# A change to a kernel

A Trainium2 kernel in raw Bass. Each change is traced through the code before it is run; then its result is given, and at the end why.

## The inputs

From the reference program:

~~~python
D_MODEL = 1024
BATCH = 1
SEQ = 1024
DEPTH = 1
CHUNK = 64
Q_BLOCK = 128
EPS = 1e-6
NEG_INF = -1e30
MLA_HEADS = 4
MLA_NOPE = 128
MLA_ROPE = 64
MLA_V = 128
Q_LORA = 256
KV_LORA = 128
ROPE_THETA = 10000.0
RWKV_HEADS = 8
RWKV_HD = 64
RWKV_W = RWKV_HEADS * RWKV_HD
DECAY_LORA = 64
AAA_LORA = 64
GATE_LORA = 128
LNX_EPS = 64e-5
MLA_OUT = MLA_HEADS * MLA_V
MIX_W = MLA_OUT + RWKV_W
MLA_IN = Q_LORA + KV_LORA + MLA_ROPE
RWKV_IN = 3 * RWKV_W + DECAY_LORA + AAA_LORA + GATE_LORA
IN_COLS = MLA_IN + RWKV_IN
MEM_TOKENS = 256
XA_HEADS = 4
XA_HD = D_MODEL // XA_HEADS
PEER_HEADS = 8
N_KEYS = 128
N_EXPERTS = N_KEYS * N_KEYS
PEER_TOPK = 16
PEER_QDIM = 256
PEER_HALF = PEER_QDIM // 2
TOKEN_BLOCK = 128
kernel_name = "hybrid_mla_rwkv7_peer_block"
~~~

The reference program's inputs, by name, type and shape:

~~~text
x: float32 [1, 1024, 1024]
mem: float32 [1, 256, 1024]
positions: int32 [1, 1024]
norm_mix_g: float32 [1, 1024]
w_in: float32 [1, 1024, 2240]
shift_mu: float32 [1, 1792]
q_norm_g: float32 [1, 256]
kv_norm_g: float32 [1, 128]
w_uq: float32 [1, 256, 768]
w_ukv: float32 [1, 128, 1024]
rw_w0: float32 [1, 512]
rw_w_up: float32 [1, 64, 512]
rw_a0: float32 [1, 512]
rw_a_up: float32 [1, 64, 512]
rw_g_up: float32 [1, 128, 512]
rw_k_k: float32 [1, 512]
rw_k_a: float32 [1, 512]
rw_r_k: float32 [1, 8, 64]
rw_lnx_w: float32 [1, 512]
rw_lnx_b: float32 [1, 512]
w_out: float32 [1, 1024, 1024]
norm_xa_g: float32 [1, 1024]
norm_mem_g: float32 [1, 1024]
xa_wq: float32 [1, 1024, 1024]
xa_wk: float32 [1, 1024, 1024]
xa_wv: float32 [1, 1024, 1024]
xa_wo: float32 [1, 1024, 1024]
norm_ffn_g: float32 [1, 1024]
peer_wq: float32 [1, 1024, 2048]
peer_keys: float32 [1, 8, 2, 128, 128]
expert_u: float32 [1, 16384, 1024]
expert_v: float32 [1, 16384, 1024]
final_norm_g: float32 [1024]
~~~

## The kernel

This version passes the check below. Parts that the changes do not touch are left out, as marked.

~~~python
from contextlib import ExitStack
import concourse.bass as bass
import numpy as np
from concourse import mybir
F32 = mybir.dt.float32
F32R = mybir.dt.float32r
I32 = mybir.dt.int32
U32 = mybir.dt.uint32
ALU = mybir.AluOpType
ACT = mybir.ActivationFunctionType
AX = mybir.AxisListType
P = 128
D = 1024
T = 1024
KC = D // P
NT = T // P
HALF = 512
EPS = 1e-6
MLA_HEADS = 4
ROPE = 64
Q_LORA = 256
KV_LORA = 128
RW = 512
PAIRS = 4
# ... lines 25 to 31 left out
CQ, CKV, RT, KT, VT, GT, KRWD, AD, NF = 0, 2, 3, 7, 11, 15, 16, 17, 18
# ... lines 33 to 40 left out
class Stage:
# ... lines 42 to 45 left out
    def __exit__(self, *e):
        done = self.stack.__exit__(*e)
# ... lines 48 to 51 left out
    def sb(self, name, shape, dt=F32):
        return self.stack.enter_context(self.nc.sbuf_tensor(f"{self.name}_{name}", shape, dt))
    def psum(self, name, shape, dt=F32):
        return self.stack.enter_context(self.nc.psum_tensor(f"{self.name}_{name}", shape, dt))
    def sem(self, name):
        self.sems.append(self.nc.alloc_semaphore(f"{self.name}_{name}"))
        return self.sems[-1]
    def block(self):
        return self.stack.enter_context(self.nc.Block())
def col(consts, name, i=0, rows=P):
# ... lines 62 to 66 left out
def build_constants(nc, consts, cols_d):
    with Stage(nc, "const") as st:
        loaded, made = st.sem("loaded"), st.sem("made")
        block = st.block()
        @block.sync
        def _(sp):
            sp.dma_start(consts["cols"][:, :], cols_d).then_inc(loaded, 16)
            sp.wait_ge(loaded, 16)
        @block.gpsimd
        def _(pool):
# ... lines 77 to 79 left out
            nc.gpsimd.memset(consts["ident"][:, :], 0.0).then_inc(made, 1)
            pool.wait_ge(made, 2)
            nc.gpsimd.affine_select(out=consts["ident"][:, :], in_=consts["ident"][:, :], compare_op=ALU.not_equal,
                                    fill=1.0, base=0, pattern=[[-1, P]], channel_multiplier=1).then_inc(made, 1)
# ... lines 84 to 91 left out
            nc.gpsimd.affine_select(out=rot[:, 0:32], in_=rot[:, 0:32], compare_op=ALU.not_equal, fill=-1.0,
                                    base=-32, pattern=[[-1, 32]], channel_multiplier=1)
            nc.gpsimd.affine_select(out=rot[:, 32:64], in_=rot[:, 32:64], compare_op=ALU.not_equal, fill=1.0,
                                    base=0, pattern=[[-1, 32]], channel_multiplier=1).then_inc(made, 1)
# ... lines 96 to 104 left out
            for i in (0, 1, 3):
                pool.wait_ge(made, n)
                nc.gpsimd.affine_select(out=m4[:, i, :], in_=m4[:, i, :], compare_op=ALU.is_ge, fill=0.0,
                                        base=-1 if i % 2 == 0 else 0, pattern=[[1, P]],
                                        channel_multiplier=-1).then_inc(made, 1)
# ... lines 110 to 113 left out
            nc.gpsimd.affine_select(out=low[:, :], in_=low[:, :], compare_op=ALU.is_ge, fill=0.0, base=-1,
                                    pattern=[[-1, P]], channel_multiplier=1).then_inc(made, 1)
# ... lines 116 to 120 left out
            for l in range(6):
# ... lines 122 to 126 left out
                nc.gpsimd.affine_select(out=v[:, :, 0:b], in_=v[:, :, 0:b], compare_op=ALU.is_ge, fill=0.0,
                                        base=-b, pattern=[[-2 * b, P // (2 * b)], [0, b]],
                                        channel_multiplier=1).then_inc(made, 1)
                n += 1
                pool.wait_ge(made, n)
                nc.gpsimd.affine_select(out=v[:, :, 0:b], in_=v[:, :, 0:b], compare_op=ALU.is_ge, fill=0.0,
                                        base=2 * b - 1, pattern=[[2 * b, P // (2 * b)], [0, b]],
                                        channel_multiplier=-1).then_inc(made, 1)
# ... lines 135 to 141 stand in the diff
            n += 2
            pool.wait_ge(made, n)
            nc.gpsimd.memset(sm[:, :].rearrange("p (c t) -> p c t", t=CH)[:, :, 0:1], 0.0).then_inc(made, 1)
def norm_stage(nc, consts, name, src, gain, dst, width, load=None):
    halves = [(a, min(HALF, width - a)) for a in range(0, width, HALF)]
    with Stage(nc, name) as st:
# ... lines 148 to 150 left out
        loaded, sq_ready, sq_used = st.sem("loaded"), st.sem("sq_ready"), st.sem("sq_used")
# ... lines 152 to 154 left out
        def _(sp):
            if load is not None:
                for kc in range(KC):
                    sp.dma_start(src[:, kc, :], load[kc]).then_inc(loaded, 16)
        @block.scalar
        def _(act):
            for kc in range(KC):
                if load is not None:
                    act.wait_ge(loaded, 16 * KC)
# ... lines 164 to 167 left out
            for i, (a, w) in enumerate(halves):
                nc.scalar.activation(std[:, a:a + w], sums[i][:, 0:w], ACT.Sqrt, bias=consts["eps"][:, 0:1],
                                     scale=1.0 / D).then_inc(std_ready, 1)
# ... lines 171 to 175 left out
                    last = nc.tensor.matmul(sums[i][:, 0:w], consts["ones"][:, :], sq[:, kc % 2, a:a + w],
                                            start=(kc == 0), stop=(kc == KC - 1))
                last.then_inc(sq_used, 1)
        @block.vector
        def _(dve):
            if load is not None:
                dve.wait_ge(loaded, 16 * KC)
# ... lines 183 to 188 left out
class SplitInput:
    def __init__(self, nc, st, consts, src, gain=None, high=None, low=None, rstd=None):
        self.nc, self.consts, self.src, self.gain = nc, consts, src, gain
# ... lines 192 to 205 left out
    def highs(self, act, loaded=None):
        for kc in range(KC):
            if self.gain:
                act.wait_ge(self.scaled_ready, kc + 1)
            elif loaded is not None and kc == 0:
                act.wait_ge(loaded, 16)
            self.nc.scalar.activation(self.high[:, kc, :], self.part(kc), ACT.Copy).then_inc(self.high_ready, 1)
# ... lines 213 to 217 left out
    def std(self, act):
        act.wait_ge(self.sq_summed, KC // 2)
        self.nc.scalar.activation(self.rstd[:, :], self.sums[:, :, :].rearrange("p a t -> p (a t)"), ACT.Sqrt,
                                  bias=self.consts["eps"][:, 0:1], scale=1.0 / D).then_inc(self.std_ready, 1)
    def add_squares(self, pool):
        for m in range(KC // 2):
# ... lines 224 to 226 left out
            self.nc.gpsimd.tensor_tensor(self.acc[:, m % 2, :], self.sq[:, 0, :], self.sq[:, 1, :],
                                         ALU.add).then_inc(self.sq_added, 1)
# ... lines 229 to 231 left out
            last = self.nc.tensor.matmul(self.sums[:, h, :], self.consts["ones"][:, :],
                                         self.acc[:, m % 2, h * HALF:(h + 1) * HALF],
                                         start=(m == 0), stop=(m == KC // 2 - 1))
        last.then_inc(self.sq_summed, 1)
    def lows(self, dve, loaded=None):
        for kc in range(KC + 1 if self.gain else KC):
            if self.gain and kc < KC:
                if loaded is not None:
                    dve.wait_ge(loaded[kc], 16)
# ... lines 241 to 247 left out
            if k >= 0:
# ... lines 249 to 251 left out
                self.nc.vector.tensor_tensor(self.low[:, k, :], self.part(k), self.high[:, k, :].bitcast(F32),
                                             ALU.subtract).then_inc(self.low_ready, 1)
# ... lines 254 to 257 left out
class Projection:
# ... lines 259 to 272 left out
    def loads(self, sp, store=None):
# ... lines 274 to 280 left out
    def high(self, act, i, k):
        act.wait_ge(self.w_ready[i], k)
        self.nc.scalar.activation(self.wh[i][:, :], self.raw[i][:, :], ACT.Copy).then_inc(self.w_high, 1)
    def low(self, dve, i, tile):
        dve.wait_ge(self.w_high, tile + 1)
        self.nc.vector.tensor_tensor(self.wl[i][:, :], self.raw[i][:, :], self.wh[i][:, :].bitcast(F32),
                                     ALU.subtract).then_inc(self.w_low, 1)
# ... lines 288 to 293 left out
    def highs(self, act, after=None):
# ... lines 295 to 300 left out
    def first_lows(self, dve, loaded=None):
        dve.nop().then_inc(self.taken, 2)
# ... lines 303 to 318 left out
    def products(self, pe, after=None):
# ... lines 320 to 347 left out
def project_in_stage(nc, consts, x_d, xT, weights, feats_d):
    with Stage(nc, "pin") as st:
# ... lines 350 to 354 left out
        stored, loaded = [st.sem(f"stored{i}") for i in range(2)], [st.sem(f"loaded{kc}") for kc in range(KC)]
# ... lines 356 to 407 left out
def mla_prepare_stage(nc, consts, feats, feats_d, positions, cos, sin, krope):
    with Stage(nc, "mprep") as st:
# ... lines 410 to 418 left out
        loaded, sq_ready, sums_ready = st.sem("loaded"), st.sem("sq_ready"), st.sem("sums_ready")
# ... lines 420 to 428 left out
        def _(act):
# ... lines 430 to 433 left out
            nc.scalar.activation(std[:, 0, :], sums[:, 0:2, :], ACT.Sqrt, bias=consts["eps"][:, 0:1],
                                 scale=1.0 / Q_LORA).then_inc(std_ready, 1)
            nc.scalar.activation(std[:, 1, :], sums[:, 2:4, :], ACT.Sqrt, bias=consts["eps"][:, 0:1],
                                 scale=1.0 / KV_LORA).then_inc(std_ready, 1)
# ... lines 438 to 449 left out
                    last = nc.tensor.matmul(sums[:, (f // 2) * 2 + h, :], consts["ones"][:, :],
                                            sq[:, f, h * HALF:(h + 1) * HALF], start=(f != 1), stop=(f != 0))
# ... lines 452 to 474 left out
            nc.vector.tensor_scalar(ang[:, :], ang[:, :], col(consts, "inv", 0, ROPE), None, ALU.mult)
# ... lines 476 to 491 left out
def mla_stage(nc, consts, feats, cos, sin, krope, mix, w_q, w_kv, gates_d):
    scale = float((P + ROPE) ** -0.5)
# ... lines 494 to 496 left out
    before = [sum(groups[:i]) for i in range(NT + 1)]
    with Stage(nc, "mla") as st:
# ... lines 499 to 518 left out
        def _(pool):
            nc.gpsimd.memset(zeros[:, :], 0.0).then_inc(zeros_ready, 1)
            pool.wait_ge(zeros_ready, 1)
            with pool.Fori(0, NK) as j:
                pool.dma_start(gates_d[bass.ds(j, 1)].rearrange("a p t -> (a p) t"), zeros[:, :]).then_inc(cleared, 16)
            pool.wait_ge(cleared, 16 * NK)
        @block.sync
        def _(sp):
            sp.dma_start(wq[:, :, :], w_q[0]).then_inc(w_ready, 16)
            sp.dma_start(wkv[:, :], w_kv[0]).then_inc(w_ready, 16)
            with sp.Fori(1, MLA_HEADS) as h:
                sp.wait_ge(x_full, h * fills + (5 - fills))
                sp.dma_start(wq[:, :, :], w_q[bass.ds(h, 1)].rearrange("a p k c -> p (a k) c")).then_inc(w_ready, 16)
                sp.dma_start(wkv[:, :], w_kv[bass.ds(h, 1)].rearrange("a p c -> p (a c)")).then_inc(w_ready, 16)
# ... lines 533 to 597 left out
        def _(act):
# ... lines 599 to 604 left out
            nc.scalar.activation(rsum[:, 0:1], consts["ones"][:, 0:1], ACT.Copy).then_inc(x_taken, 1)
            nc.scalar.activation(rsum[:, 1:2], consts["ones"][:, 0:1], ACT.Copy).then_inc(pt_taken, 2)
            with act.Fori(0, MLA_HEADS) as h:
                act.wait_ge(x_full, h * fills + 1)
                act.wait_ge(rope_done, h + 1)
                nc.scalar.activation(qraw[:, :], x[0][0:ROPE, :, :].rearrange("p a b -> p (a b)"),
                                     ACT.Copy).then_inc(x_taken, 1)
                act.wait_ge(x_full, h * fills + 2)
                nc.scalar.activation(qn[:, :], x[1][:, :, :].rearrange("p a b -> p (a b)"),
                                     ACT.Copy).then_inc(x_taken, 1)
                act.wait_ge(x_full, h * fills + 4)
                nc.scalar.activation(kn[:, :], x[1][:, :, :].rearrange("p a b -> p (a b)"),
                                     ACT.Copy).then_inc(x_taken, 1)
                act.wait_ge(x_full, h * fills + 5)
                act.wait_ge(po_taken, h * NT + 2)
                nc.scalar.activation(v[:, :, :].rearrange("p a b -> p (a b)"),
                                     x[0][:, :, :].rearrange("p a b -> p (a b)"), ACT.Copy).then_inc(x_taken, 1)
                exps(h, 0)
                for i in range(NT):
                    for g in range(groups[i]):
# ... lines 625 to 629 left out
                        nc.scalar.activation(prT[i % 2][:, 4 * g:4 * g + m, :], pt[n % 2][:, 0:m, :],
                                             ACT.Copy).then_inc(pt_taken, 1)
# ... lines 632 to 634 left out
        def _(dve):
# ... lines 636 to 657 left out
            with dve.Fori(0, MLA_HEADS) as h:
# ... lines 659 to 664 left out
                nc.vector.tensor_tensor(qr[:, :], qr[:, :], qrot[:, :], ALU.add).then_inc(rope_done, 1)
# ... lines 666 to 673 left out
def rwkv_stage(nc, consts, feats_d, w_up_d, a_up_d, g_up_d, mix):
    decay = float(np.exp(-0.5))
    W = PAIRS * P
    with Stage(nc, "rwkv") as st:
        w_up, a_up, g_up = st.sb("w_up", [64, RW]), st.sb("a_up", [64, RW]), st.sb("g_up", [P, RW])
        rkv = st.sb("rkv", [P, 12, P])
        gd = st.sb("gd", [P, P])
        wad = st.sb("wad", [64, 2, P])
        def tile4(name, n=1):
            return st.sb(name, [P, PAIRS * n, P])
        sgw, al, gate, cum, prev, rem = (tile4(x) for x in ("sgw", "al", "gate", "cum", "prev", "rem"))
        w_t, w_inv, w_prev, w_rem = (tile4(x) for x in ("w_t", "w_inv", "w_prev", "w_rem"))
        kkr, sqk, nrm, kap, b, ta, k2 = (tile4(x) for x in ("kkr", "sqk", "nrm", "kap", "b", "ta", "k2"))
        ktrt = st.sb("ktrt", [P, PAIRS, 2, P])
        kh, bh, krm, brm, rk, bonus = (tile4(x) for x in ("kh", "bh", "krm", "brm", "rk", "bonus"))
        rhsU = st.sb("rhsU", [P, 2 * PAIRS, P])
        kr_t, br_t, v_t = (tile4(x) for x in ("kr_t", "br_t", "v_t"))
        gm = st.sb("gm", [P, 2 * PAIRS, 4, P])
# ... lines 692 to 699 stand in the diff
        q1 = tile4("q1")
        state = [tile4(f"state{c}") for c in range(2)]
        ysb, yc, sqy, std = (tile4(x) for x in ("ysb", "yc", "sqy", "std"))
        bank = [st.psum(f"bank{i}", [P, PAIRS, P]) for i in range(8)]
        rt_keep = tile4("rt_keep")
        per_tile = {}
        def sem(name, n):
            per_tile[name] = (st.sem(name), n)
            return name
        for name, n in (("loaded", 64), ("pre", 2), ("biased", 2), ("gated", 1), ("sig", 2), ("cums", 1), ("kk", 1),
# ... lines 710 to 721 stand in the diff
        def flat(x):
# ... lines 723 to 728 stand in the diff
            def wait(self, name, k):
                s, n = per_tile[name]
                self.eng.wait_ge(s, self.t * n + (self.ahead * n + k))
            def tokens(self):
                if isinstance(self.t, int):
                    return slice((self.t + self.ahead) * P, (self.t + self.ahead + 1) * P)
                return bass.ds(self.t * P + self.ahead * P, P)
        def each_tile(eng, prepare, matrices, solve):
            first = Tile(eng, 0)
            for step in range(7):
                prepare(first, step, None)
            matrices(first, None)
            with eng.Fori(0, NT - 1) as t:
                this, following = Tile(eng, t), Tile(eng, t, 1)
                solve(this, lambda step: prepare(following, step, this))
                matrices(following, this)
# ... lines 745 to 770 stand in the diff
                    inc(last, "pre")
                    for f in range(PAIRS):
                        last = nc.tensor.matmul(bank[7][:, f, :], a_up[:, f * P:(f + 1) * P], wad[:, 1, :],
                                                start=True, stop=True)
# ... lines 775 to 780 left out
            def matrices(w, before):
# ... lines 782 to 792 left out
                        last = nc.tensor.transpose(bank[6 + n % 2][:, f, :], src(f), consts["ident"][:, :])
# ... lines 794 to 798 left out
                if before:
                    before.wait("sqy", 1)
                    inc(nc.tensor.matmul(flat(bank[1]), consts["headones"][:, :], flat(sqy), start=True, stop=True),
                        "var")
# ... lines 803 to 813 stand in the diff
                    w.wait("trans_taken", 3 + e)
                    for f in range(PAIRS):
# ... lines 816 to 825 stand in the diff
                inc(nc.tensor.matmul(flat(bank[1]), consts["headones"][:, :], flat(rk), start=True, stop=True),
                    "bonus_mm")
                w.wait("masked", 8)
                for h in range(2 * PAIRS):
                    last = nc.tensor.matmul(bank[3][:, h // 2, 64 * (h % 2):64 * (h % 2) + 64], gm[:, h, 0, :],
                                            flat(v_t)[:, h * 64:(h + 1) * 64], start=True, stop=True)
                inc(last, "ux")
# ... lines 833 to 850 stand in the diff
                        w.wait("inv_t", 2 * (l - 1) + e + 1)
                        for f in range(PAIRS):
                            last = nc.tensor.matmul(bank[2 + e][:, f, :], yi[e][:, f, :], pe_s[e][:, f, :],
                                                    start=True, stop=True)
                            if l < 5:
# ... lines 856 to 861 stand in the diff
                        last = nc.tensor.matmul(bank[e][:, f, :], xi[e][:, f, :], rhsU[:, 2 * f + e, :],
                                                start=True, stop=True)
                    inc(last, "u_mm")
                w.wait("nu", 2)
                for c in range(2):
                    rows = slice(64 * c, 64 * c + 64)
# ... lines 868 to 879 left out
                for h in range(2 * PAIRS):
                    f, rows = h // 2, slice(64 * (h % 2), 64 * (h % 2) + 64)
                    last = nc.tensor.matmul(bank[4][rows, f, :], nu[:, 0, h, :], gm[:, h, 3, :], start=True, stop=True)
                inc(last, "q_mm")
                for h in range(2 * PAIRS):
                    f, rows = h // 2, slice(64 * (h % 2), 64 * (h % 2) + 64)
# ... lines 886 to 905 left out
            pe.wait_ge(w_loaded, 48)
# ... lines 907 to 913 left out
        def _(act):
            def prepare(w, step, before):
                if step == 0:
                    w.wait("loaded", 64)
# ... lines 918 to 934 left out
                if step == 5:
                    for out, x, sign in ((w_inv, cum, 1.0), (w_rem, rem, -1.0)):
                        inc(nc.scalar.activation(flat(out), flat(x), ACT.Exp, scale=sign * decay), "exps")
            def norm_squares(w):
                w.wait("yc", 1)
# ... lines 940 to 945 stand in the diff
                for n, dst in enumerate((rhsU[:, :, 0:64], kr_t, br_t, v_t)):
                    w.wait("trans", n + 1)
                    src = bank[6 + n % 2]
                    if n == 0:
                        last = nc.scalar.activation(dst, flat(src).rearrange("p (h c) -> p h c", c=64), ACT.Copy)
                    else:
                        last = nc.scalar.activation(flat(dst), flat(src), ACT.Copy)
                    inc(last, "trans_taken")
                    if n == 1 and before:
                        norm_squares(before)
                if before:
# ... lines 957 to 966 stand in the diff
            def solve(w, prepare_next):
                for l in range(1, 6):
                    for e in range(2):
                        w.wait("p_mm", 2 * (l - 1) + e + 1)
# ... lines 971 to 982 stand in the diff
            each_tile(act, prepare, matrices, solve)
            norm_squares(Tile(act, NT - 1))
            norm_std(Tile(act, NT - 1))
        @block.gpsimd
        def _(pool):
            def prepare(w, step, before):
                if step == 0:
                    w.wait("loaded", 64)
# ... lines 991 to 998 left out
            def norm(w):
                w.wait("rstd", 2)
                inc(nc.gpsimd.tensor_tensor(flat(yc), flat(yc), flat(std), ALU.mult), "normed")
                w.wait("normed", 1)
                inc(nc.gpsimd.tensor_tensor(yc[:, :, :], yc[:, :, :], cols_over(consts, "lnw", PAIRS, P), ALU.mult),
                    "normed")
                w.wait("normed", 2)
# ... lines 1006 to 1015 stand in the diff
                for c in range(2):
                    end = w_t[:, :, c * CH + CH - 1:c * CH + CH].broadcast_to([P, PAIRS, P])
                    inc(nc.gpsimd.tensor_tensor(diag[c][:, :, :], over_heads(consts["ident"][:, :]), end, ALU.mult),
# ... lines 1019 to 1034 stand in the diff
            def prepare(w, step, before):
                if step == 1:
                    w.wait("pre", 1)
                    inc(nc.vector.tensor_tensor(sgw[:, :, :], bank[6][:, :, :], cols_over(consts, "w0", PAIRS, P),
                                                ALU.add), "biased")
# ... lines 1040 to 1057 left out
                if step == 4:
                    w.wait("sqrt", 1)
                    nc.vector.tensor_scalar(flat(nrm), flat(nrm), 1e-12, None, ALU.max)
                    dve.drain()
                    nc.vector.reciprocal(flat(nrm), flat(nrm))
# ... lines 1063 to 1069 stand in the diff
                    nc.vector.tensor_tensor(ktrt[:, :, 0, :], kap[:, :, :], w_prev[:, :, :], ALU.mult)
                    inc(nc.vector.tensor_tensor(ktrt[:, :, 1, :], rkv[:, 0:4, :], w_t[:, :, :], ALU.mult), "ktrt")
                if step == 5:
                    dve.drain()
                    w.wait("exps", 4)
                    nc.vector.tensor_tensor(flat(krm), flat(k2), flat(w_rem), ALU.mult)
                    inc(nc.vector.tensor_tensor(flat(brm), flat(b), flat(w_rem), ALU.mult), "rem")
                if step == 6:
                    nc.vector.tensor_tensor(flat(kh), flat(k2), flat(w_inv), ALU.mult)
                    inc(nc.vector.tensor_tensor(flat(bh), flat(b), flat(w_inv), ALU.mult), "khbh")
# ... lines 1080 to 1085 stand in the diff
                w.wait("std", 1)
                part = std[:, half * 2:half * 2 + 2, :]
                inc(nc.vector.reciprocal(part, part), "rstd")
            def matrices(w, before):
                if before:
# ... lines 1091 to 1129 stand in the diff
                for c in range(2):
                    w.wait("at_mm", c + 1)
                    nc.vector.tensor_tensor(at[c][:, :, :], bank[c][:, :, :], over_heads(consts["headones"][:, :]),
                                            ALU.mult)
# ... lines 1134 to 1150 left out
def residual_stage(nc, consts, name, weights, acts, src, dst, load=None):
    with Stage(nc, name) as st:
        x = SplitInput(nc, st, consts, acts)
        proj = Projection(nc, st, weights, KC, x)
        loaded = st.sem("loaded")
        block = st.block()
        @block.sync
        def _(sp):
            proj.first_loads(sp)
            if load is not None:
                sp.dma_start(src[:, :, :], load.rearrange("k p t -> p k t")).then_inc(loaded, 16)
# ... lines 1162 to 1170 left out
        def _(dve):
            proj.first_lows(dve)
            if load is not None:
                dve.wait_ge(loaded, 16)
            def take(i, tile):
                at = bass.ds(tile, 1) if not isinstance(tile, int) else slice(tile, tile + 1)
                nc.vector.tensor_tensor(dst[:, at, :].rearrange("p a t -> p (a t)"),
                                        src[:, at, :].rearrange("p a t -> p (a t)"), proj.product(i),
                                        ALU.add).then_inc(proj.taken, 1)
# ... lines 1180 to 1207 left out
def memory_stage(nc, memn, w_k, w_v, k, v):
    hd = D // XH
    with Stage(nc, "kv") as st:
# ... lines 1211 to 1240 left out
        def _(act):
            for h in range(XH):
                for kind, dst in enumerate((k, v)):
                    n = 2 * h + kind
                    act.wait_ge(mm_done, n + 1)
                    nc.scalar.activation(dst[:, h, :], ps[n % 4][:, :], ACT.Copy).then_inc(taken, 1)
def cross_attention_stage(nc, consts, qo, k, v):
    hd = D // XH
    scale = float(hd ** -0.5)
    with Stage(nc, "xa") as st:
# ... lines 1251 to 1317 left out
        def _(act):
# ... lines 1319 to 1324 left out
            def transposed(h, s):
                for m in range(2):
                    act.wait_ge(pt_full, h * 4 + (2 * s + m + 1))
                    act.wait_ge(po_taken, h * 4 + (2 * s + 2))
                    nc.scalar.activation(prT[:, m, :], pt[m][:, :, :].rearrange("p a b -> p (a b)"),
                                         ACT.Copy).then_inc(pt_taken, 1)
# ... lines 1331 to 1382 left out
HOME_ROWS = 4
# ... lines 1384 to 1399 left out
def peer_stage(nc, consts, h, high, low, rstd, w_query, keys_d, expert_u, expert_uv, fin_row, scores_d, hidden_d, gates_d, h_d,
               out, low_home, high_home):
    LOW = -3.0e38
    RING = 3
# ... lines 1404 to 1407 left out
    with Stage(nc, "peer") as st:
# ... lines 1409 to 1421 left out
        tok_i, tok = st.sb("tok_i", [P, NT], I32), st.sb("tok", [P, NT])
# ... lines 1423 to 1438 left out
            early_rows = low_home["rows"] + [home.enter_context(nc.sbuf_tensor(f"peer_rows{i}", [P, 2 * D], F32))
                                             for i in range(HOME_ROWS, RING_IN)]
# ... lines 1441 to 1445 left out
        ah, al = ([st.sb(f"{x}{i}", [P, HALF], F32R) for i in range(RING)] for x in ("ah", "al"))
# ... lines 1447 to 1470 left out
        done = [raw[0], raw[1], hid[0], hid[1]]
# ... lines 1472 to 1674 left out
                    last = nc.tensor.matmul(ps[2][:, a, :], consts["ones"][:, :],
                                            sq_sum[:, m % 2, a * HALF:(a + 1) * HALF],
                                            start=(m == 0), stop=(m == KC // 2 - 1))
# ... lines 1678 to 2052 left out
            nc.vector.tensor_copy(identr[:, :], consts["ident"][:, :])
# ... lines 2054 to 2103 left out
def build(nc, a, out):
    with ExitStack() as ctx:
        def sb(name, shape, dt=F32):
            return ctx.enter_context(nc.sbuf_tensor(name, shape, dt))
        consts = {"cols": sb("cols", [P, NCOLS]), "ones": sb("ones", [P, P]), "eps": sb("eps", [P, 2]),
                  "ident": sb("ident", [P, P])}
# ... lines 2110 to 2116 left out
        feats_d = nc.dram_tensor("feats_d", (NF, P, T), F32).ap()
# ... lines 2118 to 2149 left out
        low_home = {"rows": rows, "rest": [sb(f"rest{p}", [P, KC, HALF]) for p in range(2)]}
        high_home = {"rows": [sb(f"late_rows{i}", [P, 2 * D]) for i in range(RING_OUT)],
                     "in": [sb(f"late_in{i}", [P, 2 * D]) for i in range(2)]}
# ... lines 2153 to 2160 left out
    def vec(name, rows=P):
# ... lines 2162 to 2184 left out
    half = np.float32(10000.0) ** (-np.arange(0, ROPE, 2, dtype=np.float32) / np.float32(ROPE))
# ... lines 2186 to 2213 left out
~~~

## The check

Each version is built for the chip and then run in the instruction-level simulator with its race detector on. The run must end, and the outputs must be finite and agree with the reference within bounds. A version can fail by a data race, a semaphore race, a deadlock, NaN or inf, wrong values, a read of memory that it has not written, or a refusal by the build. The simulator fills memory that was never written with NaN and refuses most reads of bytes that still belong to an earlier tile.

## Change 1, to the kernel above

~~~diff
--- before.py
+++ after.py
@@ -135,7 +135,7 @@
                 n += 1
                 pool.wait_ge(made, n)
             v = m4[:, 2, :].rearrange("p (j y) -> p j y", y=2)[:, :, 1]
-            nc.gpsimd.affine_select(out=v, in_=v, compare_op=ALU.not_equal, fill=-1.0, base=0,
+            nc.gpsimd.affine_select(out=v, in_=v, compare_op=ALU.not_equal, fill=1.0, base=0,
                                     pattern=[[-2, 64]], channel_multiplier=1).then_inc(made, 1)
             sm = consts["scanmask"]
             nc.gpsimd.memset(sm[:, :], 1.0).then_inc(made, 1)
@@ -692,8 +692,8 @@
         lb = [tile4(f"lb{e}") for e in range(2)]
         xi = [tile4(f"xi{e}") for e in range(2)]
         yi = [tile4(f"yi{e}") for e in range(2)]
-        tmp = [tile4(f"tmp{e}") for e in range(2)]
-        ll = st.sb("ll", [P, 2, 5, PAIRS, P])
+        level_t = st.sb("level_t", [P, 6, P])
+        bonus_kept, gate_kept = tile4("bonus_kept"), tile4("gate_kept")
         pe_s = [tile4(f"pe_s{e}") for e in range(2)]
         nu = st.sb("nu", [P, 2, 2 * PAIRS, 64])
         at, diag, es = ([tile4(f"{x}{c}") for c in range(2)] for x in ("at", "diag", "es"))
@@ -710,12 +710,12 @@
                         ("sqk", 1), ("norms", 1), ("sqrt", 1), ("k2", 1), ("exps", 4), ("ktrt", 1), ("khbh", 1),
                         ("rem", 1), ("rk", 2), ("kept", 1), ("gate_mm", 1), ("gate", 1), ("bonus_mm", 1), ("bonus", 1),
                         ("trans", 4), ("trans_taken", 4), ("gram", 8), ("masked", 8), ("lb_mm", 2), ("lb", 2),
-                        ("ux", 1), ("ux_taken", 1), ("level", 10), ("inv", 12), ("inv_t", 10), ("p_mm", 10), ("p_taken", 10),
+                        ("ux", 1), ("ux_taken", 1), ("preset", 2), ("copied", 2), ("inv", 12), ("inv_t", 10), ("p_mm", 10), ("p_taken", 10),
                         ("z_mm", 10), ("u_mm", 2), ("nu", 2), ("at_mm", 2), ("e_mm", 2), ("diag", 2), ("at", 2),
                         ("q_mm", 1), ("q1", 1), ("chain", 2), ("state", 2), ("y_mm", 1), ("y", 1), ("mean", 1),
                         ("yc", 1), ("sqy", 1), ("var", 1), ("std", 1), ("rstd", 2), ("normed", 4), ("done", 1)):
             sem(name, n)
-        w_loaded = st.sem("w_loaded")
+        w_loaded, masks_made, blocks_seen = (st.sem(x) for x in ("w_loaded", "masks_made", "blocks_seen"))
         block = st.block()
         def inc(ins, name, n=1):
             return ins.then_inc(per_tile[name][0], n)
@@ -723,6 +723,8 @@
             return x[:, :, :].rearrange("p a b -> p (a b)")
         def over_heads(c):
             return c.unsqueeze(1).broadcast_to([P, PAIRS, P])
+        def where(masks, l):
+            return over_heads(masks[:, l, :]).bitcast(U32)
         class Tile:
             def __init__(self, eng, t, ahead=0):
                 self.eng, self.t, self.ahead = eng, t, ahead
@@ -745,26 +747,28 @@
             solve(Tile(eng, NT - 1), lambda step: None)
         @block.sync
         def _(sp):
-            def load(tok):
+            def load(tok, before):
                 inc(sp.dma_start(rkv[:, :, :], feats_d[RT:GT, :, tok].rearrange("f p t -> p f t")), "loaded", 16)
-                inc(sp.dma_start(gd[:, :], feats_d[GT, :, tok]), "loaded", 16)
                 inc(sp.dma_start(wad[:, 0, :], feats_d[KRWD, 64:P, tok]), "loaded", 16)
                 inc(sp.dma_start(wad[:, 1, :], feats_d[AD, 0:64, tok]), "loaded", 16)
+                if before:
+                    before.wait("gate_mm", 1)
+                inc(sp.dma_start(gd[:, :], feats_d[GT, :, tok]), "loaded", 16)
             sp.dma_start(w_up[:, :], w_up_d).then_inc(w_loaded, 16)
             sp.dma_start(a_up[:, :], a_up_d).then_inc(w_loaded, 16)
             sp.dma_start(g_up[:, :], g_up_d).then_inc(w_loaded, 16)
-            load(slice(0, P))
+            load(slice(0, P), None)
             with sp.Fori(0, NT - 1) as t:
                 start = sp.snap(t * P + P)
                 Tile(sp, t).wait("bonus", 1)
-                load(bass.ds(start, P))
+                load(bass.ds(start, P), Tile(sp, t))
         @block.tensor
         def _(pe):
             def prepare(w, step, before):
                 if step == 1:
                     w.wait("gated", 1)
                     if before:
-                        before.wait("lb", 2)
+                        before.wait("gate", 1)
                     for f in range(PAIRS):
                         last = nc.tensor.matmul(bank[6][:, f, :], w_up[:, f * P:(f + 1) * P], wad[:, 0, :],
                                                 start=True, stop=True)
@@ -803,11 +807,11 @@
                 w.wait("khbh", 1)
                 for h in range(2 * PAIRS):
                     f, rows = h // 2, slice(64 * (h % 2), 64 * (h % 2) + 64)
-                    if h >= 2:
-                        w.wait("masked", h - 1)
-                    nc.tensor.matmul(bank[4 + h % 2][:, 0:2, :], kh[rows, f, :], ktrt[rows, f, :, :],
+                    if h >= 4:
+                        w.wait("masked", h - 3)
+                    nc.tensor.matmul(bank[2 + h % 4][:, 0:2, :], kh[rows, f, :], ktrt[rows, f, :, :],
                                      start=True, stop=True)
-                    inc(nc.tensor.matmul(bank[4 + h % 2][:, 2:4, :], bh[rows, f, :], ktrt[rows, f, :, :],
+                    inc(nc.tensor.matmul(bank[2 + h % 4][:, 2:4, :], bh[rows, f, :], ktrt[rows, f, :, :],
                                          start=True, stop=True), "gram")
                 for e in range(2):
                     rows = slice(64 * e, 64 * e + 64)
@@ -816,10 +820,6 @@
                         last = nc.tensor.matmul(bank[6 + e][:, f, :], ktrt[rows, f, 0, :], bh[rows, f, :],
                                                 start=True, stop=True)
                     inc(last, "lb_mm")
-                for f in range(PAIRS):
-                    last = nc.tensor.matmul(bank[2][:, f, :], g_up[:, f * P:(f + 1) * P], gd[:, :],
-                                            start=True, stop=True)
-                inc(last, "gate_mm")
                 w.wait("rk", 2)
                 if before:
                     before.wait("std", 1)
@@ -833,18 +833,23 @@
             def solve(w, prepare_next):
                 for l in range(1, 6):
                     for e in range(2):
+                        if l == 1:
+                            w.wait("lb", e + 1)
                         if l == 1 and e == 1:
                             w.wait("bonus", 1)
-                        w.wait("level", 2 * (l - 1) + e + 1)
                         w.wait("inv", 2 * (l - 1) + e + 1)
                         for f in range(PAIRS):
-                            last = nc.tensor.matmul(bank[e][:, f, :], ll[:, e, l - 1, f, :], xi[e][:, f, :],
+                            last = nc.tensor.matmul(bank[e][:, f, :], lb[e][:, f, :], xi[e][:, f, :],
                                                     start=True, stop=True)
                         inc(last, "p_mm")
                     if l == 1:
+                        w.wait("inv_t", 1)
+                        for f in range(PAIRS):
+                            last = nc.tensor.matmul(bank[6][:, f, :], g_up[:, f * P:(f + 1) * P], gd[:, :],
+                                                    start=True, stop=True)
+                        inc(last, "gate_mm")
                         w.wait("ux_taken", 1)
-                        w.wait("gate", 1)
-                    else:
+                    elif l > 2:
                         prepare_next(l - 1)
                     for e in range(2):
                         w.wait("p_taken", 2 * (l - 1) + e + 1)
@@ -856,6 +861,8 @@
                                 last = nc.tensor.matmul(bank[4 + e][:, f, :], pe_s[e][:, f, :], yi[e][:, f, :],
                                                         start=True, stop=True)
                         inc(last, "z_mm")
+                    if l == 2:
+                        prepare_next(1)
                 for e in range(2):
                     w.wait("inv", 10 + e + 1)
                     for f in range(PAIRS):
@@ -940,6 +947,7 @@
                 inc(nc.scalar.activation(flat(sqy), flat(yc), ACT.Square), "sqy")
             def norm_std(w):
                 w.wait("var", 1)
+                w.wait("copied", 2)
                 inc(nc.scalar.activation(flat(std), flat(bank[1]), ACT.Sqrt, bias=consts["eps"][:, 1:2],
                                          scale=1.0 / CH), "std")
             def matrices(w, before):
@@ -957,10 +965,6 @@
                     norm_std(before)
                     before.wait("q1", 1)
                 inc(nc.scalar.activation(rt_keep[:, :, :], ktrt[:, :, 1, :], ACT.Copy), "kept")
-                if before:
-                    before.wait("done", 1)
-                w.wait("gate_mm", 1)
-                inc(nc.scalar.activation(flat(gate), flat(bank[2]), ACT.Copy), "gate")
                 w.wait("ux", 1)
                 inc(nc.scalar.activation(rhsU[:, :, 64:128], flat(bank[3]).rearrange("p (h c) -> p h c", c=64),
                                          ACT.Copy), "ux_taken")
@@ -971,12 +975,18 @@
                         if l >= 2:
                             w.wait("z_mm", 2 * (l - 2) + e + 1)
                         inc(nc.scalar.activation(flat(pe_s[e]), flat(bank[e]), ACT.Copy), "p_taken")
-                    prepare_next(l - 1)
+                    if l == 1:
+                        w.wait("gate_mm", 1)
+                        inc(nc.scalar.activation(flat(gate), flat(bank[6]), ACT.Copy), "gate")
+                    if l == 2:
+                        prepare_next(0)
+                    if l > 1:
+                        prepare_next(l - 1)
                 for e in range(2):
                     w.wait("u_mm", e + 1)
                     inc(nc.scalar.activation(nu[:, :, :, :].rearrange("p w (f e) c -> p e f w c", e=2)[:, e],
-                                             bank[e][:, :, :].rearrange("p f (w c) -> p f w c", w=2), ACT.Copy,
-                                             scale=-1.0), "nu")
+                                             bank[e][:, :, :].rearrange("p f (w c) -> p f w c", w=2),
+                                             ACT.Copy), "nu")
                 prepare_next(5)
                 w.wait("y_mm", 1)
                 inc(nc.scalar.activation(flat(ysb), flat(bank[5]), ACT.Copy), "y")
@@ -1006,10 +1016,41 @@
                 inc(nc.gpsimd.tensor_tensor(yc[:, :, :], yc[:, :, :], cols_over(consts, "lnb", PAIRS, P), ALU.add),
                     "normed")
                 w.wait("normed", 3)
-                inc(nc.gpsimd.tensor_tensor(flat(yc), flat(yc), flat(bonus), ALU.add), "normed")
+                inc(nc.gpsimd.tensor_tensor(flat(yc), flat(yc), flat(bonus_kept), ALU.add), "normed")
                 w.wait("normed", 4)
-                inc(nc.gpsimd.tensor_tensor(mix[:, 4:8, w.tokens()], yc[:, :, :], gate[:, :, :], ALU.mult), "done")
+                inc(nc.gpsimd.tensor_tensor(mix[:, 4:8, w.tokens()], yc[:, :, :], gate_kept[:, :, :], ALU.mult), "done")
+            def make_masks():
+                nc.gpsimd.memset(level_t[:, :, :], 1.0).then_inc(masks_made, 1)
+                pool.wait_ge(masks_made, 1)
+                n = 1
+                for l in range(1, 6):
+                    b = 1 << l
+                    v = level_t[:, l, :].rearrange("p (j y) -> p j y", y=2 * b)
+                    nc.gpsimd.memset(v[:, :, 0:b], 0.0).then_inc(masks_made, 1)
+                    nc.gpsimd.affine_select(out=v[:, :, b:2 * b], in_=v[:, :, b:2 * b], compare_op=ALU.is_ge, fill=0.0,
+                                            base=0, pattern=[[-2 * b, P // (2 * b)], [0, b]],
+                                            channel_multiplier=1).then_inc(masks_made, 1)
+                    n += 2
+                    pool.wait_ge(masks_made, n)
+                    nc.gpsimd.affine_select(out=v[:, :, b:2 * b], in_=v[:, :, b:2 * b], compare_op=ALU.is_ge, fill=0.0,
+                                            base=b - 1, pattern=[[2 * b, P // (2 * b)], [0, b]],
+                                            channel_multiplier=-1).then_inc(masks_made, 1)
+                    n += 1
+            def keep(w, before):
+                if before:
+                    before.wait("done", 1)
+                w.wait("bonus", 1)
+                inc(nc.gpsimd.tensor_tensor(bonus_kept[:, :, :], bonus[:, :, :], over_heads(consts["ones"][:, :]),
+                                            ALU.mult), "copied")
+                w.wait("gate", 1)
+                inc(nc.gpsimd.tensor_tensor(gate_kept[:, :, :], gate[:, :, :], over_heads(consts["ones"][:, :]),
+                                            ALU.mult), "copied")
             def matrices(w, before):
+                if before:
+                    before.wait("u_mm", 2)
+                for e in range(2):
+                    inc(nc.gpsimd.tensor_tensor(yi[e][:, :, :], over_heads(consts["ident"][:, :]),
+                                                over_heads(consts["ident"][:, :]), ALU.mult), "preset")
                 if before:
                     before.wait("at", 2)
                 w.wait("exps", 4)
@@ -1019,16 +1060,14 @@
                         "diag")
                 if before:
                     norm(before)
-                for l in range(1, 6):
-                    for e in range(2):
-                        if l == 1:
-                            w.wait("lb", e + 1)
-                        inc(nc.gpsimd.tensor_tensor(ll[:, e, l - 1, :, :], lb[e][:, :, :],
-                                                    over_heads(consts["level"][:, l, :]), ALU.mult), "level")
             def solve(w, prepare_next):
                 for step in range(7):
                     prepare_next(step)
-            each_tile(pool, prepare, matrices, solve)
+            def matrices_and_keep(w, before):
+                matrices(w, before)
+                keep(w, before)
+            make_masks()
+            each_tile(pool, prepare, matrices_and_keep, solve)
             norm(Tile(pool, NT - 1))
         @block.vector
         def _(dve):
@@ -1063,7 +1102,8 @@
                     dve.drain()
                     nc.vector.tensor_tensor(flat(kap), flat(kkr), flat(nrm), ALU.mult)
                     dve.drain()
-                    nc.vector.tensor_tensor(flat(b), flat(kap), flat(al), ALU.mult)
+                    nc.vector.scalar_tensor_tensor(out=flat(b), in0=flat(kap), scalar=-1.0, in1=flat(al), op0=ALU.mult,
+                                                   op1=ALU.mult)
                     w.wait("exps", 2)
                     if before:
                         before.wait("kept", 1)
@@ -1080,6 +1120,7 @@
             def center(w):
                 w.wait("mean", 1)
                 w.wait("y", 1)
+                w.wait("copied", 2)
                 inc(nc.vector.scalar_tensor_tensor(out=flat(yc), in0=flat(bank[0]), scalar=-1.0 / CH, in1=flat(ysb),
                                                    op0=ALU.mult, op1=ALU.add), "yc")
             def invert_std(w, half):
@@ -1091,39 +1132,37 @@
                     center(before)
                 for h in range(2 * PAIRS):
                     w.wait("gram", h + 1)
-                    inc(nc.vector.tensor_tensor(gm[:, h, :, :], bank[4 + h % 2][:, :, :], consts["mask4"][:, :, :],
+                    inc(nc.vector.tensor_tensor(gm[:, h, :, :], bank[2 + h % 4][:, :, :], consts["mask4"][:, :, :],
                                                 ALU.mult), "masked")
-                    if before and h in (3, 4):
-                        invert_std(before, h - 3)
+                dve.drain()
+                gv = gm[:, :, :, :].rearrange("p (f e) w c -> p f e w c", e=2)
                 for e in range(2):
                     w.wait("lb_mm", e + 1)
                     inc(nc.vector.tensor_tensor(lb[e][:, :, :], bank[6 + e][:, :, :], over_heads(consts["lower"][:, :]),
                                                 ALU.mult), "lb")
-                dve.drain()
-                gv = gm[:, :, :, :].rearrange("p (f e) w c -> p f e w c", e=2)
-                for e in range(2):
                     inc(nc.vector.tensor_tensor(xi[e][:, :, :], gv[:, :, e, 2, :], over_heads(consts["ident"][:, :]),
                                                 ALU.add), "inv")
-                    nc.vector.tensor_tensor(tmp[e][:, :, :], lb[e][:, :, :], over_heads(consts["level"][:, 0, :]),
-                                            ALU.mult)
-                dve.drain()
+                w.wait("bonus_mm", 1)
+                inc(nc.vector.tensor_tensor(bonus[:, :, :], bank[1][:, :, :], rkv[:, 8:12, :], ALU.mult), "bonus")
                 for e in range(2):
-                    inc(nc.vector.scalar_tensor_tensor(out=yi[e][:, :, :], in0=tmp[e][:, :, :], scalar=-1.0,
-                                                       in1=over_heads(consts["ident"][:, :]), op0=ALU.mult,
-                                                       op1=ALU.add), "inv_t")
-                w.wait("bonus_mm", 1)
+                    w.wait("preset", e + 1)
+                    dve.nop().then_inc(blocks_seen, 1)
+                    inc(nc.vector.copy_predicated(yi[e][:, :, :], where(consts["level"], 0), bank[6 + e][:, :, :]),
+                        "inv_t")
                 if before:
-                    before.wait("done", 1)
-                inc(nc.vector.tensor_tensor(bonus[:, :, :], bank[1][:, :, :], rkv[:, 8:12, :], ALU.mult), "bonus")
+                    for half in range(2):
+                        invert_std(before, half)
                 dve.drain()
             def solve(w, prepare_next):
+                dve.wait_ge(masks_made, 16)
                 for l in range(1, 6):
                     for e in range(2):
                         w.wait("z_mm", 2 * (l - 1) + e + 1)
-                        inc(nc.vector.tensor_tensor(flat(xi[e]), flat(xi[e]), flat(bank[2 + e]), ALU.subtract), "inv")
+                        dve.nop().then_inc(blocks_seen, 1)
+                        inc(nc.vector.copy_predicated(xi[e][:, :, :], where(level_t, l), bank[2 + e][:, :, :]), "inv")
                         if l < 5:
-                            inc(nc.vector.tensor_tensor(flat(yi[e]), flat(yi[e]), flat(bank[4 + e]), ALU.subtract),
-                                "inv_t")
+                            inc(nc.vector.copy_predicated(yi[e][:, :, :], where(consts["level"], l),
+                                                          bank[4 + e][:, :, :]), "inv_t")
                     if l > 1:
                         prepare_next(l - 1)
                     dve.drain()
~~~

### Trace

1. The diff, hunk by hunk.
 - `mask4[:, 2]` gets fill 1.0 instead of -1.0.
 - `tmp` and `ll` go; `level_t`, `bonus_kept`, `gate_kept` come.
 - Semaphore `level` goes; `preset`, `copied`, `masks_made`, `blocks_seen` come.
 - `where()` gives a U32 mask.
 - The `gd` load moves last, behind `gate_mm`.
 - PE `pre` waits `gate`.
 - Grams rotate over banks 2..5 instead of 4..5.
 - `gate_mm` moves to solve, bank 6; `p_mm` reads `lb`; PE step 1 moves behind the l=2 products.
 - ACT: `norm_std` waits `copied`; the `gate` copy moves to solve; step 0 moves to l=2; `nu` loses scale -1.
 - Pool: `make_masks`, `keep`, a preset of `yi`; the `ll` products go.
 - DVE: `b` is negated; `copy_predicated` updates `xi` and `yi`; `center` waits `copied`; `bonus` loses its `done` wait; `invert_std` moves last.

2. Signs. `b = (kap * -1) * al`, so `bh` and `brm` are negated. Gram parts 2 and 3, `lb` and `br_t` follow. `xi = I + mask*gram` now has +1 times a negated value, which equals the old -1 times the positive one. `yi` is the identity with bank 6+e copied in at level 0, replacing `-tmp + I`. The products carry one negated factor, so a copy replaces a subtraction. `nu` is no longer negated, but the printed `gm[:, h, 3, :]` product pairs it with `bh`; the two minus signs meet. The parts from `kh` hold no `b`. The `e_mm` lines are left out. Nothing printed disagrees.

3. Is using the whole `lb` instead of the level-masked one right? `xi` and `yi` are block diagonal with blocks of b at level l. Block (i,j) of `D^-1 L D^-1` uses only `L_ij`, and the select keeps only that level's block, which was zero before. For l=1, b=2: `level_t` keeps columns y in 2..3 with p-4j >= 0 and 1+4j-p >= 0, so rows 4j, 4j+1 by columns 4j+2, 4j+3. This is the upper block `xi` needs. At l=5, b=32, it is rows 64j..64j+31 by columns 64j+32..64j+63. The algebra holds.

4. Mask counts. The memset gives 1; each level adds 2, waits, then adds 1. Waits are 3, 6, 9, 12, 15; the final total is 1+15 = 16, which equals `dve.wait_ge(masks_made, 16)`. At each wait only the awaited increments have been issued. `blocks_seen` has no waiter.

5. Operand legality. `copy_predicated` has one PSUM input, an SBUF mask and an SBUF output, all starting at partition 0. The VectorE limit of one PSUM tensor input, as the Trainium skill has it, is kept. Pool operands are all SBUF. The bitcast keeps 4 bytes per element. SBUF shrinks by 24 KiB and grows by 7 KiB per partition.

6. Gram banks. h=0..3 write banks 2..5 without a `masked` wait; h=4 waits `masked` 1, h=7 waits `masked` 4, matching the reuse distance. Could the previous tile's bank 2 or 3 still be read? PE takes `before.wait("sqy", 1)` before the grams; `sqy` follows `yc`, made by DVE in `center` after its whole solve, and ACT issues `sqy` after its own solve. The Trainium skill gives DVE and ACT strict FIFO queues. All PSUM readers of that solve have passed. `ux` in bank 3 waits `masked` 8.

7. Bank 6. `lb_mm` e=0 fills it; DVE reads it for `lb` and for `inv_t` 1. PE waits `inv_t` 1 before `gate_mm`. ACT reads it and raises `gate`; `pre` waits `gate`. Bank 7: l=1 e=1 products wait `inv_t` 2, and prepare(1) comes after the l=2 products. Banks 2..5 in z at l=1: `ux_taken` and `masked` 8 cover them. Bank 1: e=1 of `p_mm` waits `bonus`. No overlap is found.

8. `yi` and `xi`. Pool presets `yi` after `before.wait("u_mm", 2)`, by which time PE has finished every z product; DVE waits `preset` e+1. `inv` totals 2+10 = 12, `inv_t` 2+8 = 10, as declared. A drain separates DVE's successive updates of `xi`, and `z_mm` covers PE's reads.

9. `bonus`, `gate`, `std`, `yc` without `done`. DVE rewrites `bonus` for t+1 after `center(t)`, which waits `copied` 2 of t. ACT rewrites `gate` after `norm_std(t)`, which waits the same. `copied(t)` follows Pool's `done(t-1)`, so `yc` and `std` of t-1 are no longer read when rewritten. `bonus_kept` and `gate_kept` are rewritten behind `before.wait("done", 1)`. Tile 0 has no earlier reader; tile 7 has its `keep` issued in the last loop trip.

10. Loads. The t+1 load waits `bonus(t)`, loads three pieces, then waits `gate_mm(t)` before `gd`. Readers need all 64, so `loaded` never lets a partial load through. ACT step 0 at l=2 follows its `gate_mm` wait.

11. Deadlock. Pool's `keep(w)` blocks on `gate(w)`: PE needs `lb`, `inv`, `bonus`, `inv_t` 1, all from DVE, plus `preset`, which Pool issued earlier. DVE issues `bonus` before waiting `preset`, and `std` comes from ACT after `var`. At l=2 PE sends z before waiting `gated`; ACT sends `p_taken` before step 0; DVE takes z, then step 1 waits `pre`. `copied(before)` was issued before Pool's solve. No cycle appears.

12. Removed `level` waits. They also ordered Pool's `diag(w)` read of `w_t` before ACT's rewrite in prepare(w+1). What orders it now? `diag(w)` precedes Pool's prepare steps for w+1, and `kk`, `sqk` or `k2` may carry the order into ACT through `norms`. The Pool prepare lines and ACT's first `exps` are left out, so this rests on unseen lines and no printed line shows a fault.

13. Forecast. The riskiest printed access is grams in banks 2 and 3, closed by `before.wait("sqy", 1)`. The `w_t` reuse stays a residual doubt about a data race. The signs, counts and waits agree, so a pass is expected.

Verdict before the run: it passes the check (chance of passing: 81 in 100).

### Result

The version passed the check. It also gave the right result on a Trainium2 chip.

## Why change 1 passed

A near version failed with a data race:

~~~text
RaceCondition: Single-core race (core 0)
READ(rwkv_gd) without proper synchronization with prior op WRITE(rwkv_gd) that updates rwkv_loaded to 96, but this READ only waited on rwkv_loaded >= 64 since its last clear or decrement (184 increments before that are not counted). The prior op is SDMA packets on HWDGE queue of SP (qSPDynamicHW) engines 0,1,2,3,4,5,6,7,8,9,10,11,12,13,14,15 (#64 on engine 0).
[cut]
~~~

From that version to this one:

~~~diff
--- before.py
+++ after.py
@@ -748,17 +748,19 @@
         @block.sync
         def _(sp):
-            def load(tok):
+            def load(tok, before):
                 inc(sp.dma_start(rkv[:, :, :], feats_d[RT:GT, :, tok].rearrange("f p t -> p f t")), "loaded", 16)
-                inc(sp.dma_start(gd[:, :], feats_d[GT, :, tok]), "loaded", 16)
                 inc(sp.dma_start(wad[:, 0, :], feats_d[KRWD, 64:P, tok]), "loaded", 16)
                 inc(sp.dma_start(wad[:, 1, :], feats_d[AD, 0:64, tok]), "loaded", 16)
+                if before:
+                    before.wait("gate_mm", 1)
+                inc(sp.dma_start(gd[:, :], feats_d[GT, :, tok]), "loaded", 16)
             sp.dma_start(w_up[:, :], w_up_d).then_inc(w_loaded, 16)
             sp.dma_start(a_up[:, :], a_up_d).then_inc(w_loaded, 16)
             sp.dma_start(g_up[:, :], g_up_d).then_inc(w_loaded, 16)
-            load(slice(0, P))
+            load(slice(0, P), None)
             with sp.Fori(0, NT - 1) as t:
                 start = sp.snap(t * P + P)
                 Tile(sp, t).wait("bonus", 1)
-                load(bass.ds(start, P))
+                load(bass.ds(start, P), Tile(sp, t))
         @block.tensor
         def _(pe):
@@ -842,4 +844,9 @@
                         inc(last, "p_mm")
                     if l == 1:
+                        w.wait("inv_t", 1)
+                        for f in range(PAIRS):
+                            last = nc.tensor.matmul(bank[6][:, f, :], g_up[:, f * P:(f + 1) * P], gd[:, :],
+                                                    start=True, stop=True)
+                        inc(last, "gate_mm")
                         w.wait("ux_taken", 1)
                     elif l > 2:
@@ -855,9 +862,4 @@
                                                         start=True, stop=True)
                         inc(last, "z_mm")
-                    if l == 1:
-                        for f in range(PAIRS):
-                            last = nc.tensor.matmul(bank[6][:, f, :], g_up[:, f * P:(f + 1) * P], gd[:, :],
-                                                    start=True, stop=True)
-                        inc(last, "gate_mm")
                     if l == 2:
                         prepare_next(1)
~~~

The easiest place to break was `gd`, a single buffer. Before the change, PE issued `gate_mm` in `matrices`, ahead of `bonus_mm`. The Trainium skill states that matmuls complete in program order, so SP's `wait("bonus", 1)` also covered the read of `gd`. Change 1 moves `gate_mm` into `solve`, and `bonus` no longer says anything about it.

The near version still loaded `gd` second, behind `bonus` alone. Tile 0 brings `loaded` to 64; tile 1's `rkv` makes 80 and its `gd` 96. The message names exactly that pair: a read that waited for 64 against the `gd` write that raises `loaded` to 96. The message does not name the reader, but `gate_mm` is the only printed read of `gd` that comes after `bonus`, and the wait on it ended the race; so the reader is tile 0's `gate_mm`.

This version loads `gd` last, after `before.wait("gate_mm", 1)`. It also issues `gate_mm` before the l=1 z products instead of after them, which by itself orders nothing between the load and the read. `gate_mm` is raised by its last matmul, so every read of `gd` has ended before the overwrite. The rule, from the code and the message, is that a refill must wait on a signal that covers the engines' last reads of the buffer.

No cycle follows on the printed lines: tile t's `gate_mm` needs nothing of tile t+1, and ACT sends `prepare_next(0)` after its own `gate_mm` wait. That the order without this line would corrupt data on the chip is not run; this version gave the right result there.

The trace in hindsight. The forecast was right. Step 10 decided it: "loads three pieces, then waits `gate_mm(t)` before `gd`" is the line that the near version lacked. Step 10 gave it one sentence, and step 13 ranked "grams in banks 2 and 3" as riskiest instead.

The recounts agree: 16 for `masks_made`, 24 KiB against 7 KiB, 12 for `inv`, 10 for `inv_t`.

Steps 2 and 12 rested on left-out lines: the `e_mm` products, and the order of the `w_t` rewrite, where "`kk`, `sqk` or `k2` may carry the order" was a guess. The pass shows that the signs agree and that the race detector saw no race on `w_t` in this run; it does not show which line orders it.

To carry over. When a read of a single-buffered input moves later on its engine, check whether the semaphore that gates the next load of that buffer is still raised after the read; here `bonus` no longer was, and `gate_mm` had to be waited for.
